# A change to a kernel

A Trainium2 kernel in raw Bass. Each change is traced through the code before it is run; then its result is given, and at the end why.

## The inputs

From the reference program:

~~~python
D_MODEL = 1024
BATCH = 1
SEQ = 256
DEPTH = 2
N_CONV_LAYERS = DEPTH // 2
N_MLA_LAYERS = DEPTH - N_CONV_LAYERS
CONV_WIDTH = 3
V_HEAD_DIM = 128
N_HEADS = D_MODEL // V_HEAD_DIM
QK_NOPE_DIM = 128
QK_ROPE_DIM = 64
KV_LORA_RANK = D_MODEL // 4
Q_LORA_RANK = 3 * D_MODEL // 8
D_FF = -(-8 * D_MODEL // (3 * 256)) * 256
ROPE_THETA = 10000.0
RMS_EPS = 1e-6
Q_BLOCK = 128
DEPTH_2 = 1
CHUNK = 64
LEFT_CHUNKS = 8
A_HEADS = 8
A_HEAD_DIM = 64
A_WIDTH = A_HEADS * A_HEAD_DIM
REL_CLIP = 128
B_HEADS = 4
B_HEAD_DIM = 128
B_WIDTH = B_HEADS * B_HEAD_DIM
CONV_K = 4
PEER_HEADS = 8
N_KEYS = 128
N_EXPERTS = N_KEYS * N_KEYS
PEER_TOPK = 16
D_KEY = 256
PEER_BLOCK = 128
EPS = 1e-6
IN_SIZES = [A_WIDTH, A_WIDTH, A_WIDTH, 2 * B_WIDTH, B_WIDTH, B_WIDTH, B_HEADS, B_HEADS, D_MODEL, D_MODEL]
IN_COLS = sum(IN_SIZES)
_drawn_inputs = setup_inputs
def setup_inputs(seed=0):
    out = dict(first_inputs(seed))
    for name, value in second_inputs(seed + 1).items():
        if name != "x":
            out[name + "_2"] = value
    return out
def setup_inputs(seed=0):
    import zlib
    import numpy as np
    out = dict(_drawn_inputs(seed))
    spreads = {}
    factors = {'conv_ffn_norm_g': 5.12,
     'kv_norm_g': 8.0,
     'kv_latent_norm_g': 8.0,
     'mla_norm_g': 8.0,
     'mla_q_norm_g': 8.0,
     'mla_ffn_norm_g': 5.635,
     'b_ada_2': 3.042,
     'norm1_g_2': 8.0,
     'conv_b_2': 200.0,
     'b_igate_2': 64.0,
     'rel_bias_2': 8.0,
     'mlstm_norm_g_2': 29.341,
     'norm2_g_2': 21.28,
     'final_g_2': 21.281}
    for name, (base, spread) in spreads.items():
        noise = np.random.default_rng([zlib.crc32(name.encode()), seed]).standard_normal(out[name].shape)
        drawn = base * np.exp(spread * noise) if base else spread * noise
        out[name] = __import__('jax').numpy.asarray(drawn.astype(out[name].dtype))
    for name, factor in factors.items():
        out[name] = (out[name] * factor).astype(out[name].dtype)
    return out
~~~

## The kernel

This version passes the check below. Parts that the changes do not touch are left out, as marked.

~~~python
from contextlib import ExitStack
import numpy as np
import concourse.bass as bass
from concourse import mybir
ALU = mybir.AluOpType
ACT = mybir.ActivationFunctionType
F32 = mybir.dt.float32
F32R = mybir.dt.float32r
U32 = mybir.dt.uint32
I32 = mybir.dt.int32
AX = mybir.AxisListType.X
P = 128
T = 256
TB = T // P
D = 1024
DC = D // P
FF = 2816
FT = FF // P
HEADS = 8
NOPE, ROPE = 128, 64
KVR, QR = 256, 384
KC, QC = KVR // P, QR // P
EPS = 1e-6
MLA_SCALE = float(NOPE + ROPE) ** -0.5
CW = 3
CK = 4
AH, AHD = 8, 64
BH, BD = 4, 128
CHUNK, CLIP = 64, 128
PH, NK, TOPK = 8, 128, 16
NEG = -1e30
LOWEST = -3e38
ROUND = 12582912.0
TWO_PI_PARTS = (6.28125, 1.935303211212158203125e-3, 3.9683743166540886e-09)
PI_BELOW = 3.1415925
RING = 3
LEAD = 2
STAGES = [("conv_in", 3 * DC), ("conv_out", DC), ("ffn1", 3 * FT), ("latent", 7), ("uq", 6), ("ukv", 4),
          ("attn_out", DC), ("ffn2", 3 * FT), ("proj", 45), ("branch", DC), ("mix_out", DC),
          ("peer_q", 2 * PH), ("peer", 2 * NK)]
FIRST = {}
BLOCKS = 0
for _name, _count in STAGES:
    FIRST[_name] = BLOCKS
    BLOCKS += _count
MOD_BANK = (FIRST["ffn2"] + 2) % RING
NORMS = [("conv", DC, 1), ("ffn1", DC, 1), ("mla", DC, 2), ("qlat", QC, 1), ("kvlat", KC, 1), ("ffn2", DC, 1),
         ("final", DC, 0), ("mix", DC, 1), ("peer", DC, 1), ("final2", DC, 0)]
NORM_NO = {n: i for i, (n, _, _) in enumerate(NORMS)}
GAIN = {}
GAINS = 0
for _name, _count in [("conv", DC), ("ffn1", DC), ("kv", DC), ("mla", DC), ("kvlat", KC), ("qlat", QC), ("ffn2", DC),
                      ("final", DC), ("norm1", DC), ("norm2", DC), ("final2", DC), ("mlstm", BH), ("c", DC),
                      ("b_ada", 6 * DC), ("conv_w", CW * DC), ("conv2_w", CK * 2 * BH), ("conv2_b", 2 * BH),
                      ("inv_freq", 1)]:
    GAIN[_name] = GAINS
    GAINS += _count
def block_no(const, trip=None, per_trip=1):
    return (const, trip, per_trip)
def number(block):
    const, trip, per_trip = block
    return const if trip is None else const + trip * (RING * per_trip)
def lap(block):
    const, trip, per_trip = block
    return const // RING if trip is None else const // RING + trip * per_trip
def after(block, k):
    return (block[0] + k,) + block[1:]
def wait(eng, sem, value):
    if isinstance(value, int) and value <= 0:
        return
    eng.wait_ge(sem, value)
GATE_TAIL = 4
GATE_TRIPS = (T // 4 - GATE_TAIL) // (2 * RING)
EARLY_CHOICE = 48
EARLY = EARLY_CHOICE + RING * GATE_TRIPS + RING
assert EARLY % RING == 0 and 2 * RING * GATE_TRIPS + GATE_TAIL == T // 4 and (NK - 2) % RING == 0
CONST = {}
CONSTS = 0
for _name, _count in [("ident", P), ("iota", P), ("ones", P), ("mask", 3 * P), ("upto", P), ("past0", P + 1),
                      ("past1", 2 * P + 1)]:
    CONST[_name] = (CONSTS, CONSTS + _count)
    CONSTS += _count
def build(nc, stream, ada, gains, consts, positions, x_in, band_bias, gate_bias, sub_keys, out, put_off):
    with ExitStack() as ctx:
        place = [(nc.sbuf_base + 63) // 64 * 64]
        def sem(name):
            return ctx.enter_context(nc.semaphore(name))
        def sb(name, shape, dt=F32):
            t = nc.alloc_sbuf_tensor_at(name, shape, dt, offset=place[0])
            place[0] += (int(np.prod(shape[1:])) * 4 + 31) // 32 * 32
            assert place[0] <= nc.sbuf_usable_end, (name, place[0])
            return t
        h = sb("h", [P, DC, T])
        xh = sb("xh", [P, DC, T], F32R)
        xl = sb("xl", [P, DC, T], F32R)
        raw = sb("raw", [P, RING, 1024])
        wh = sb("wh", [P, RING, 1024], F32R)
        wl = sb("wl", [P, RING, 1024], F32R)
        gv = sb("gv", [P, GAINS])
        mod = sb("mod", [P, 6 * DC])
        modg = sb("modg", [P, 2, DC])
        cst_at = place[0]
        cst = sb("cst", [P, CONSTS])
        cols = sb("cols", [P, 4])
        csilu = sb("csilu", [P, DC])
        sd = sb("sd", [P, T])
        rs = sb("rs", [P, T])
        i_t = sb("i_t", [P, 3, T])
        peer_at = place[0]
        w32 = sb("w32", [P, T])
        ph = sb("ph", [P, RING, T], F32R)
        pl = sb("pl", [P, RING, T], F32R)
        arena = (place[0] + 63) // 64 * 64
        place[0] = peer_at
        hot = sb("hot", [P, 2, 2, 4, P])
        place[0] = cst_at + CONST["mask"][0] * 4
        acts = sb("acts", [P, RING, T])
        assert place[0] <= cst_at + CONSTS * 4
        place[0] = max(arena, peer_at + 8 * P * 4 * 2)
        gates = sb("gates", [P, T, NK])
        place[0] = arena
        yh = sb("yh", [P, DC, T], F32R)
        yl = sb("yl", [P, DC, T], F32R)
        sq = sb("sq", [P, DC, T])
        ada_acc = sb("ada_acc", [P, 6, D])
        ada_w = sb("ada_w", [P, 2, D])
        shared = place[0]
        place[0] = arena + 2 * 8192
        sc = sb("sc", [P, 2, T])
        pr = sb("pr", [P, 2, T])
        pt = sb("pt", [P, 2, 3 * P])
        stat = sb("stat", [P, 4, 2 * AH])
        place[0] = shared
        z = sb("z", [P, T + CW - 1])
        gc = sb("gc", [P, T])
        cv = sb("cv", [P, 3, T])
        sg = sb("sg", [P, T])
        hid = sb("hid", [P, T])
        hidh = sb("hidh", [P, T], F32R)
        hidl = sb("hidl", [P, T], F32R)
        pos_i = sb("pos_i", [P, T], I32)
        ang = sb("ang", [P, 8, T])
        lat = sb("lat", [P, KC + QC, T])
        lath = sb("lath", [P, KC + QC, T], F32R)
        latl = sb("latl", [P, KC + QC, T], F32R)
        kpe = sb("kpe", [P, 2, T])
        qn = sb("qn", [P, HEADS, T])
        qpe = sb("qpe", [P, 2, 2, T])
        kn = sb("kn", [P, HEADS, T])
        vm = sb("vm", [P, TB, HEADS, NOPE])
        rt = sb("rt", [P, 2, 2 * T])
        place[0] = shared
        ga = sb("ga", [P, DC, T])
        gb = sb("gb", [P, DC, T])
        ob = sb("ob", [P, BH, T])
        qk = sb("qk", [P, 2 * BH, T])
        vb = sb("vb", [P, TB, BH, BD])
        va = sb("va", [P, TB, 4, P])
        qa = sb("qa", [P, 4, T])
        ka = sb("ka", [P, 4, T])
        gt = sb("gt", [P, TB, 2 * BH])
        gw = sb("gw", [P, TB, 3, BH])
        u = sb("u", [P, T + CK - 1])
        uc = sb("uc", [P, CK, T])
        rr = sb("rr", [P, TB, 2 * P + 1])
        dm = sb("dm", [P, 2 * P + 1])
        sv = sb("sv", [P, T])
        st = sb("st", [P, 3 * P])
        hb = sb("hb", [P, TB, BH, BD])
        ms = sb("ms", [P, 10, 2 * BH])
        place[0] = arena + 3 * 8192
        bias = sb("bias", [P, AH, 3 * P])
        sk = sb("sk", [P, 2 * PH, NK])
        gbias = sb("gbias", [P, 2 * BH])
        place[0] = arena
        qp = sb("qp", [P, 2 * PH, T])
        place[0] = shared
        s2 = sb("s2", [P, NK])
        val = sb("val", [P, 2 * PH, TOPK])
        idx = sb("idx", [P, 2 * PH, TOPK], U32)
        idxf = sb("idxf", [P, 2 * PH, TOPK])
        cand = sb("cand", [P, PH, TOPK * TOPK])
        c2 = sb("c2", [P, TOPK * TOPK])
        best = sb("best", [P, TB, PH, TOPK])
        pick = sb("pick", [P, 3, PH, TOPK], U32)
        pickf = sb("pickf", [P, 2, PH, TOPK])
        eq = sb("eq", [P, PH, TOPK, TOPK])
        key = sb("key", [P, TB, 3, PH, TOPK])
        soft = sb("soft", [P, TB, 2, PH])
        ks = sb("ks", [P, TB, 2 * PH, NK])
        wk = ctx.enter_context(nc.psum_tensor("wk", [P, 4, 512], F32))
        acc = ctx.enter_context(nc.psum_tensor("acc", [P, 4, 512], F32))
        def acc_tile(j):
            return acc[:, j // 2, (j % 2) * T:(j % 2 + 1) * T]
        raw_in = [sem(f"raw_in{i}") for i in range(RING)]
        hi_ready = sem("hi_ready")
        lo_ready = sem("lo_ready")
        block_used = sem("block_used")
        x_landed = [sem("x_landed0"), sem("x_landed1")]
        const_in = sem("const_in")
        band_in = sem("band_in")
        set_up = sem("set_up")
        squares = sem("squares")
        summed = sem("summed")
        rooted = sem("rooted")
        scaled = sem("scaled")
        normed_hi = sem("normed_hi")
        normed = sem("normed")
        gate_copied = sem("gate_copied")
        gated = sem("gated")
        conved = sem("conved")
        conved_hi = sem("conved_hi")
        conved_lo = sem("conved_lo")
        res_add = sem("res_add")
        silu_ready = sem("silu_ready")
        hid_ready = sem("hid_ready")
        hid_hi = sem("hid_hi")
        hid_lo = sem("hid_lo")
        lat_read = sem("lat_read")
        uq_read = sem("uq_read")
        ukv_read = sem("ukv_read")
        angles = sem("angles")
        trig = sem("trig")
        scored = sem("scored")
        masked = sem("masked")
        expd = sem("expd")
        probs = sem("probs")
        turned = sem("turned")
        pt_ready = sem("pt_ready")
        mixed = sem("mixed")
        mixed_hi = sem("mixed_hi")
        mixed_lo = sem("mixed_lo")
        ada_in = [sem("ada_in0"), sem("ada_in1")]
        csilu_ready = sem("csilu_ready")
        ada_added = sem("ada_added")
        ada_done = sem("ada_done")
        mod_summed = sem("mod_summed")
        mod_ready = sem("mod_ready")
        proj_dve = sem("proj_dve")
        proj_act = sem("proj_act")
        sigmoids = sem("sigmoids")
        conv2 = sem("conv2")
        silu2 = sem("silu2")
        gate_exp = sem("gate_exp")
        gates_ready = sem("gates_ready")
        decays = sem("decays")
        decay_sums = sem("decay_sums")
        decay_max = sem("decay_max")
        decay_exp = sem("decay_exp")
        weighted = sem("weighted")
        w_turned = sem("w_turned")
        st_ready = sem("st_ready")
        m_mixed = sem("m_mixed")
        m_out = sem("m_out")
        m_sq = sem("m_sq")
        m_root = sem("m_root")
        m_normed = sem("m_normed")
        m_turned = sem("m_turned")
        m_gated = sem("m_gated")
        m_hi = sem("m_hi")
        m_lo = sem("m_lo")
        branch_sum = sem("branch_sum")
        branch_hi = sem("branch_hi")
        branch_lo = sem("branch_lo")
        qp_ready = sem("qp_ready")
        key_scored = sem("key_scored")
        key_read = sem("key_read")
        best_sub = sem("best_sub")
        best_exp = sem("best_exp")
        keys_ready = sem("keys_ready")
        keys_turned = sem("keys_turned")
        i_ready = sem("i_ready")
        hot_ready = sem("hot_ready")
        hot_used = sem("hot_used")
        gates_kept = sem("gates_kept")
        act_ready = sem("act_ready")
        act_sent = [sem(f"act_sent{i}") for i in range(RING)]
        act_back = [sem(f"act_back{i}") for i in range(RING)]
        w_ready = sem("w_ready")
        w_hi = sem("w_hi")
        w_lo = sem("w_lo")
        conv_step = sem("conv_step")
        step = sem("step")
        out_sent = sem("out_sent")
        def const(name):
            a, b = CONST[name]
            return cst[:, a:b]
        def gain(name, k=0):
            return gv[:, GAIN[name] + k:GAIN[name] + k + 1]
        def squares_before(name):
            return sum(n for _, n, _ in NORMS[:NORM_NO[name]])
        def scaled_before(name):
            return sum(n * max(k, 1) for _, n, k in NORMS[:NORM_NO[name]])
        def normed_before(name):
            return sum(n * k for _, n, k in NORMS[:NORM_NO[name]])
        added = {name: i * DC for i, name in enumerate(["conv_out", "ffn1", "attn_out", "ffn2", "mix_out", "peer"])}
        def attention_base(kind):
            return 0 if kind == "latent" else HEADS
        block = ctx.enter_context(nc.Block())
        CONST_LOADS = 3
        @block.sync
        def _(sp):
            for half in range(2):
                sp.dma_start(h[:, half * 4:half * 4 + 4], x_in[:, half * 4:half * 4 + 4]).then_inc(x_landed[half], 16)
            for n in range(RING):
                sp.dma_start(raw[:, n], stream[n]).then_inc(raw_in[n], 16)
            with sp.Fori(1, BLOCKS // RING) as i:
                for k in range(RING):
                    sp.wait_ge(lo_ready, i * RING + (k - RING + 1))
                    sp.dma_start(raw[:, k], stream[bass.ds(i * RING + k, 1)].rearrange("a p n -> (a p) n")
                                 ).then_inc(raw_in[k], 16)
            for n in range(BLOCKS // RING * RING, BLOCKS):
                sp.wait_ge(lo_ready, n - RING + 1)
                sp.dma_start(raw[:, n % RING], stream[n]).then_inc(raw_in[n % RING], 16)
            sp.wait_ge(scaled, scaled_before("final2") + DC)
            sp.dma_start(out, sq[:]).then_inc(out_sent, 16)
            sp.wait_ge(out_sent, 16)
        @block.gpsimd
        def _(pool):
            pool.wait_ge(csilu_ready, 1)
            for n in range(6 * DC):
                part, k = divmod(n, DC)
                wait(pool, ada_added, n - 1)
                pool.dma_start(ada_w[:, n % 2], ada[k * P:(k + 1) * P, part * D:(part + 1) * D]).then_inc(ada_in[n % 2], 16)
            pool.wait_ge(mod_summed, 6)
            pool.dma_start(bias[:], band_bias).then_inc(band_in, 16)
            pool.dma_start(sk[:], sub_keys).then_inc(band_in, 16)
            pool.dma_start(gbias[:], gate_bias).then_inc(band_in, 16)
            p0 = FIRST["peer"]
            pool.wait_ge(lo_ready, p0 + LEAD)
            with pool.Fori(0, EARLY // RING) as t:
                for k in range(RING):
                    blk = block_no(p0 + LEAD + k, t)
                    s = blk[0] % RING
                    pool.wait_ge(hi_ready, number(blk) + 1)
                    pool.tensor_tensor(wl[:, s], raw[:, s], wh[:, s].bitcast(F32), ALU.subtract).then_inc(lo_ready, 1)
            for k in range(RING):
                pool.wait_ge(act_sent[k], 16 * (EARLY // RING - 1))
            with pool.Fori(0, EARLY // RING - 1) as t:
                for k in range(RING):
                    pool.wait_ge(w_ready, t * RING + (k + 1))
                    pool.dma_start(acts[:, k], put_off[bass.ds(t * RING + k, 1)].rearrange("a p n -> (a p) n")
                                   ).then_inc(act_back[k], 16)
        @block.tensor
        def _(pe):
            def three(out_ap, a_hi, a_lo, b_hi, b_lo, start, stop, skip=False):
                pe.matmul(out_ap, a_hi, b_hi, start=start, stop=False, skip_group_check=skip)
                pe.matmul(out_ap, a_hi, b_lo, start=False, stop=False, skip_group_check=skip)
                return pe.matmul(out_ap, a_lo, b_hi, start=False, stop=stop, skip_group_check=skip)
            def ready(blk):
                pe.wait_ge(lo_ready, number(blk) + 1)
            def piece(w, blk, lo, hi):
                return w[:, blk[0] % RING, lo:hi]
            def features(blk, bank, ah, al, first_wait=None):
                ready(blk)
                for c in range(DC):
                    if first_wait is not None:
                        pe.wait_ge(normed, first_wait + c + 1)
                    mm = three(wk[:, bank, 0:T], piece(wh, blk, c * P, c * P + P), piece(wl, blk, c * P, c * P + P),
                               ah[:, c], al[:, c], c == 0, c == DC - 1)
                mm.then_inc(block_used, 1)
            def tokens(blk, bank, ah, al, n, first_wait=None):
                ready(blk)
                for c in range(DC):
                    if first_wait is not None:
                        pe.wait_ge(normed, first_wait + c + 1)
                    for b in range(TB):
                        mm = three(wk[:, bank, b * P:b * P + n], ah[:, c, b * P:(b + 1) * P], al[:, c, b * P:(b + 1) * P],
                                   piece(wh, blk, c * P, c * P + n), piece(wl, blk, c * P, c * P + n),
                                   c == 0 and b == 0, c == DC - 1, skip=True)
                mm.then_inc(block_used, 1)
            def norm_sum(name, c):
                if c == 0:
                    wait(pe, rooted, NORM_NO[name])
                pe.wait_ge(squares, squares_before(name) + c + 1)
                n = NORMS[NORM_NO[name]][1]
                mm = pe.matmul(wk[:, 3, 0:T], const("ones"), sq[:, c], start=c == 0, stop=c == n - 1)
                if c == n - 1:
                    mm.then_inc(summed, 1)
            def norm_sums(name, first=0):
                for c in range(first, NORMS[NORM_NO[name]][1]):
                    norm_sum(name, c)
            pe.wait_ge(const_in, 16 * CONST_LOADS)
            norm_sums("conv")
            def conv_tile(c, blk, first):
                wait(pe, gate_copied, c)
                features(blk, 0, xh, xl, normed_before("conv") if first else None)
                wait(pe, gated, c)
                features(after(blk, 1), 1, xh, xl)
                wait(pe, conved, c)
                features(after(blk, 2), 2, xh, xl)
            conv_tile(0, block_no(0), True)
            with pe.Fori(1, DC) as c:
                conv_tile(c, block_no(0, c), False)
            def add_out(stage, ah, al, done, count, norm):
                for c in range(DC):
                    blk = block_no(FIRST[stage] + c)
                    if c == 0:
                        pe.wait_ge(done, count)
                    wait(pe, res_add, added[stage] + c - 2 if c >= RING else 0)
                    features(blk, blk[0] % RING, ah, al)
                    if c >= 2:
                        norm_sum(norm, c - 2)
                norm_sums(norm, DC - 2)
            add_out("conv_out", yh, yl, conved_lo, DC, "ffn1")
            def mod_sums(part):
                pe.wait_ge(ada_added, (part + 1) * DC)
                for j in range(part * DC, (part + 1) * DC):
                    mm = pe.matmul(wk[:, MOD_BANK, j:j + 1], ada_acc[:, part, (j % DC) * P:(j % DC + 1) * P],
                                   const("ones")[:, 0:1], start=True, stop=True)
                mm.then_inc(mod_summed, 1)
            def ffn(stage, norm, turn):
                first = FIRST[stage]
                base = turn * FT
                def w2(blk, j, start, stop):
                    ready(blk)
                    pe.wait_ge(hid_lo, base + j + 1)
                    for o in range(DC):
                        mm = three(acc_tile(o), piece(wh, blk, o * P, o * P + P), piece(wl, blk, o * P, o * P + P),
                                   hidh[:], hidl[:], start and o % 2 == 0, stop, skip=True)
                    mm.then_inc(block_used, 1)
                b0 = first % RING
                features(block_no(first), b0, xh, xl, normed_before(norm))
                features(block_no(first + 1), (b0 + 1) % RING, xh, xl)
                def triple(j, blk, start):
                    pe.wait_ge(silu_ready, base + j)
                    features(blk, b0, xh, xl)
                    pe.wait_ge(hid_ready, base + j)
                    features(after(blk, 1), (b0 + 1) % RING, xh, xl)
                    w2(after(blk, 2), j - 1, start, False)
                triple(1, block_no(first + 2), True)
# ... lines 432 to 437 left out
            for k in range(7):
                blk = block_no(FIRST["latent"] + k)
                wait(pe, lat_read, k - 2)
                if k == 0:
                    features(blk, blk[0] % RING, xh, xl, base)
                elif k < 4:
                    features(blk, blk[0] % RING, xh, xl)
                elif k == 4:
                    features(blk, blk[0] % RING, yh, yl, base + DC)
# ... lines 447 to 504 left out
                def turn(i):
                    n = h0 + i
                    wait(pe, pt_ready, n - 1)
                    for b in range(TB):
                        pe.wait_ge(probs, TB * n + b + 1)
                        for k in range(b + 1):
                            at = (b + k) * P
                            mm = pe.transpose(acc[:, n % 2, at:at + P], pr[:, b, k * P:(k + 1) * P], const("ident"))
                    mm.then_inc(turned, 1)
# ... lines 514 to 556 left out
            def proj(k):
                blk = block_no(FIRST["proj"] + k)
                bank = blk[0] % RING
                if k == 0:
                    tokens(blk, bank, xh, xl, 2 * BH, base)
                elif 9 <= k < 17:
                    s = (k - 9) % 4
# ... lines 564 to 568 left out
                    for b in range(TB):
                        for c in range(2):
                            mm = three(wk[:, b], xh[:, 2 * s + c, b * P:(b + 1) * P], xl[:, 2 * s + c, b * P:(b + 1) * P],
                                       piece(wh, blk, c * 512, c * 512 + 512), piece(wl, blk, c * 512, c * 512 + 512),
                                       s == 0 and c == 0, s == 3 and c == 1)
                    mm.then_inc(block_used, 1)
                else:
# ... lines 576 to 579 left out
                    elif k > RING:
                        pe.wait_ge(proj_dve, k - RING + 1)
                    features(blk, bank, xh, xl)
            for k in range(13):
                proj(k)
            pe.wait_ge(silu2, 2 * BH)
            def m_scores(unit):
                i, b = divmod(unit, TB)
                n = (b + 1) * P
                pe.wait_ge(decays, i + 1)
                if b == 0:
                    pe.matmul(acc[:, 0, 0:P + 1], const("upto"), rr[:, 0, 0:P + 1], start=True, stop=True)
                else:
                    pe.matmul(acc[:, 0, 0:T + 1], const("upto"), rr[:, 1], start=True, stop=False, skip_group_check=True)
                    pe.matmul(acc[:, 0, 0:P + 1], const("ones"), rr[:, 0, 0:P + 1], start=False, stop=True,
                              skip_group_check=True)
                pe.matmul(acc[:, 1, 0:n], qk[:, i, b * P:n], qk[:, BH + i, 0:n], start=True, stop=True
                          ).then_inc(decay_sums, 1)
# ... lines 598 to 623 left out
            def two_more(i, half):
                if 30 + 2 * i + half < 45:
                    proj(30 + 2 * i + half)
# ... lines 627 to 630 left out
            for k in range(DC):
# ... lines 632 to 639 left out
                mm.then_inc(block_used, 1)
            add_out("mix_out", xh, xl, branch_lo, DC, "peer")
            base = normed_before("peer")
            for k in range(2 * PH):
                blk = block_no(FIRST["peer_q"] + k)
                wait(pe, qp_ready, k - 2)
                features(blk, blk[0] % RING, xh, xl, base if k == 0 else None)
            pe.wait_ge(qp_ready, 2 * PH)
            pe.wait_ge(band_in, 48)
# ... lines 649 to 656 left out
            def early(i, k, blk):
                if not isinstance(i, int) or i >= RING:
                    pe.wait_ge(act_ready, i + (1 - RING))
                features(blk, k, xh, xl)
            for i in range(RING):
                early(i, i, block_no(p0 + i))
# ... lines 663 to 675 left out
            def gate_group(g, par):
                pe.wait_ge(hot_ready, g + 1)
                if not isinstance(g, int) or g >= 2:
                    pe.wait_ge(gates_kept, g - 1)
                for j in range(4):
                    mm = pe.matmul(acc[:, 2 + par, j * P:(j + 1) * P], hot[:, par, 1, j], hot[:, par, 0, j],
                                   start=True, stop=True)
                mm.then_inc(hot_used, 1)
            def gates_and_early(t, first_trip):
                for k in range(RING):
                    for par in range(2):
                        gate_group(2 * k + par if first_trip else t * (2 * RING) + (2 * k + par), par)
                    if first_trip:
                        early(EARLY_CHOICE + k, k, block_no(p0 + EARLY_CHOICE + k))
                    else:
                        early(t * RING + (EARLY_CHOICE + k), k, block_no(p0 + EARLY_CHOICE + k, t))
# ... lines 692 to 699 left out
            def experts_out(blk, i, k, start, stop):
                ready(blk)
                pe.wait_ge(w_lo, i + 1)
                for o in range(DC):
                    mm = three(acc_tile(o), piece(wh, blk, o * P, o * P + P), piece(wl, blk, o * P, o * P + P),
                               ph[:, k], pl[:, k], start and o % 2 == 0, stop, skip=True)
                mm.then_inc(block_used, 1)
            pe.wait_ge(gates_kept, T // 4)
# ... lines 708 to 712 left out
            def pair(i, k, blk):
                pe.wait_ge(act_ready, i)
                features(blk, (k + 1) % RING, xh, xl)
                experts_out(after(blk, 1), i, k, False, False)
            p1 = p0 + 2 * EARLY
            pe.wait_ge(act_ready, EARLY)
            features(block_no(p1), 0, xh, xl)
            pair(EARLY, 0, block_no(p1 + 1))
            with pe.Fori(0, (NK - 2 - EARLY) // RING) as t:
# ... lines 722 to 726 left out
        def _(sc_e):
            def hi(blk):
                n = number(blk)
                sc_e.wait_ge(raw_in[blk[0] % RING], (lap(blk) + 1) * 16)
                wait(sc_e, block_used, n - (RING - 1))
                nc.scalar.activation(wh[:, blk[0] % RING], raw[:, blk[0] % RING], ACT.Copy).then_inc(hi_ready, 1)
            def ahead(blk):
                if blk[1] is None and blk[0] + LEAD >= BLOCKS:
                    return
                hi(after(blk, LEAD))
            def used(blk):
                sc_e.wait_ge(block_used, number(blk) + 1)
            def square(name, c, src, src_sem=None, src_base=0):
                if c == 0:
                    wait(sc_e, normed, normed_before(name))
                if src_sem is not None:
                    sc_e.wait_ge(src_sem, src_base + c + 1)
                nc.scalar.activation(sq[:, c], src[:, c], ACT.Square).then_inc(squares, 1)
# ... lines 745 to 771 left out
            hi(block_no(1))
            norm("conv", h, splits=[(xh, 0, None)], first=DC)
            nc.scalar.activation(csilu[:], gv[:, GAIN["c"]:GAIN["c"] + DC], ACT.Silu).then_inc(csilu_ready, 1)
            sc_e.wait_ge(angles, 1)
            nc.scalar.activation(ang[:, 7], ang[:, 3], ACT.Sin).then_inc(trig, 1)
            nc.scalar.activation(ang[:, 6], ang[:, 4], ACT.Sin, bias=cols[:, 1:2], scale=-1.0).then_inc(trig, 1)
            def conv_tile(c, blk):
                ahead(blk)
                used(blk)
                wait(sc_e, gated, c)
                nc.scalar.activation(gc[:], wk[:, 0, 0:T], ACT.Copy).then_inc(gate_copied, 1)
                ahead(after(blk, 1))
                ahead(after(blk, 2))
                sc_e.wait_ge(conved, c + 1)
                dst = yh[:, c] if isinstance(c, int) else yh[:, bass.ds(c, 1)].rearrange("p a t -> p (a t)")
                nc.scalar.activation(dst, cv[:, 2], ACT.Copy).then_inc(conved_hi, 1)
# ... lines 788 to 790 left out
            def add_out(stage, norm_name):
                for c in range(DC):
                    ahead(block_no(FIRST[stage] + c))
                    if c >= 1:
                        square(norm_name, c - 1, h, res_add, added[stage])
            add_out("conv_out", "ffn1")
            def ffn(stage, norm_name, turn, res):
                first = FIRST[stage]
                base = turn * FT
                b0 = first % RING
                norm(norm_name, h, res_add, res, splits=[(xh, 0, None)], first=DC - 1)
                def silu(blk, j):
                    used(blk)
                    wait(sc_e, hid_ready, base + j)
                    nc.scalar.activation(sg[:], wk[:, b0, 0:T], ACT.Silu).then_inc(silu_ready, 1)
                def split_hid(j, used_before):
                    sc_e.wait_ge(hid_ready, base + j + 1)
                    sc_e.wait_ge(block_used, used_before)
                    nc.scalar.activation(hidh[:], hid[:], ACT.Copy).then_inc(hid_hi, 1)
                ahead(block_no(first))
                silu(block_no(first), 0)
                ahead(block_no(first + 1))
                def triple(j, blk):
                    ahead(blk)
                    split_hid(j - 1, number(blk))
                    silu(blk, j)
                    ahead(after(blk, 1))
                    ahead(after(blk, 2))
# ... lines 819 to 824 left out
            ffn("ffn1", "ffn1", 0, 0)
            norm("mla", h, res_add, DC, splits=[(xh, 0, None), (yh, 0, None)])
            for k in range(7):
                ahead(block_no(FIRST["latent"] + k))
# ... lines 829 to 837 left out
                def exps(i):
                    for b in range(TB):
                        sc_e.wait_ge(masked, TB * (h0 + i) + b + 1)
                        wait(sc_e, turned, h0 + i)
                        nc.scalar.activation(pr[:, b, 0:(b + 1) * P], sc[:, b, 0:(b + 1) * P], ACT.Exp,
                                             bias=stat[:, 0, TB * i + b:TB * i + b + 1],
                                             accum_out=stat[:, 1, TB * i + b:TB * i + b + 1]).then_inc(expd, 1)
                def keep_hi(j):
                    if kind == "latent":
                        sc_e.wait_ge(mixed, j + 1)
                        nc.scalar.activation(yh[:, j], acc[:, 2 + j % 2, 0:T], ACT.Copy).then_inc(mixed_hi, 1)
                    elif j % 2 == 1:
                        sc_e.wait_ge(mixed, h0 + j + 1)
                        nc.scalar.activation(yh[:, j // 2], acc[:, 2 + (j // 2) % 2, 0:T], ACT.Copy).then_inc(mixed_hi, 1)
# ... lines 852 to 869 left out
            norm("final", h, res_add, 3 * DC)
            norm("mix", h, scaled, scaled_before("final"), splits=[(xh, 0, 0)])
            def proj(k):
                blk = block_no(FIRST["proj"] + k)
# ... lines 874 to 900 left out
            def m_exps(unit):
                n = (unit % TB + 1) * P
                sc_e.wait_ge(decay_max, unit + 1)
                nc.scalar.activation(dm[:, 1:n + 1], dm[:, 1:n + 1], ACT.Exp, bias=ms[:, 0, unit:unit + 1]
                                     ).then_inc(decay_exp, 1)
                nc.scalar.activation(ms[:, 1, unit:unit + 1], ms[:, 0, unit:unit + 1], ACT.Exp).then_inc(decay_exp, 1)
# ... lines 907 to 927 left out
            for k in range(DC):
                ahead(block_no(FIRST["branch"] + k))
                sc_e.wait_ge(branch_sum, k + 1)
                nc.scalar.activation(xh[:, k], uc[:, 2], ACT.Copy).then_inc(branch_hi, 1)
            add_out("mix_out", "peer")
            norm("peer", h, res_add, 4 * DC, splits=[(xh, 0, 3)], first=DC - 1)
            for k in range(2 * PH):
                blk = block_no(FIRST["peer_q"] + k)
# ... lines 936 to 944 left out
            def activate(blk, i, k):
                used(blk)
                nc.scalar.activation(acts[:, k], wk[:, k, 0:T], ACT.Gelu_apprx_tanh).then_inc(act_ready, 1)
            def early(i, k, lap_no, blk, keep=False):
                ahead(blk)
                if not isinstance(lap_no, int) or lap_no > 0:
                    sc_e.wait_ge(act_sent[k], 16 * lap_no)
                activate(blk, i, k)
                if not keep:
                    sc_e.wait_ge(act_ready, i + 1)
                    row = put_off[i] if isinstance(i, int) else put_off[bass.ds(i, 1)].rearrange("a p n -> (a p) n")
                    sc_e.dma_start(row, acts[:, k]).then_inc(act_sent[k], 16)
# ... lines 957 to 971 left out
            def gate_group(g, par):
                sc_e.wait_ge(hot_used, g + 1)
                at = g * 4
                tok = (gates[:, at:at + 4] if isinstance(g, int) else gates[:, bass.ds(at, 4)]).rearrange("p t k -> p (t k)")
                nc.scalar.activation(tok, acc[:, 2 + par], ACT.Copy).then_inc(gates_kept, 1)
# ... lines 977 to 987 left out
            def weights_hi(i, k, blk):
                sc_e.wait_ge(w_ready, i + 1)
                if blk is not None:
                    used(blk)
                nc.scalar.activation(ph[:, k], w32[:], ACT.Copy).then_inc(w_hi, 1)
            p_out = p0 + EARLY
            weights_hi(0, 0, None)
# ... lines 995 to 1006 left out
            def later(blk, i, k):
                ahead(blk)
                used(blk)
                sc_e.wait_ge(w_ready, i - 2)
                nc.scalar.activation(acts[:, k], wk[:, k, 0:T], ACT.Gelu_apprx_tanh).then_inc(act_ready, 1)
            p1 = p0 + 2 * EARLY
            later(block_no(p1), EARLY, 0)
            def pair(i, k, blk):
                sc_e.wait_ge(w_ready, i + 1)
                sc_e.wait_ge(block_used, number(blk) - 4)
                nc.scalar.activation(ph[:, k], w32[:], ACT.Copy).then_inc(w_hi, 1)
                later(blk, i + 1, (k + 1) % RING)
                ahead(after(blk, 1))
# ... lines 1020 to 1025 left out
            sc_e.wait_ge(w_ready, NK)
            nc.scalar.activation(ph[:, (NK - 1) % RING], w32[:], ACT.Copy).then_inc(w_hi, 1)
            norm("final2", h, res_add, 5 * DC)
        @block.vector
        def _(dve):
            v = nc.vector
            done = [0]
            def chain(ins):
                done[0] += 1
                ins.then_inc(step, 1)
                dve.wait_ge(step, done[0])
            def lo(blk):
                s = blk[0] % RING
                dve.wait_ge(hi_ready, number(blk) + 1)
                v.tensor_tensor(wl[:, s], raw[:, s], wh[:, s].bitcast(F32), ALU.subtract).then_inc(lo_ready, 1)
            def ahead(blk):
                if blk[1] is None and blk[0] + LEAD >= BLOCKS:
                    return
                lo(after(blk, LEAD))
            def used(blk):
                dve.wait_ge(block_used, number(blk) + 1)
# ... lines 1047 to 1053 left out
                def scale(g, c, to):
                    v.scalar_tensor_tensor(out=to, in0=src[:, c], scalar=g(c), in1=rs[:], op0=ALU.mult,
                                           op1=ALU.mult).then_inc(scaled, 1)
# ... lines 1057 to 1061 left out
                    def rest(c):
                        dve.wait_ge(normed_hi, hi0 + s * n + c + 1)
                        a, b = sq[:, c], th[:, off + c].bitcast(F32)
                        if shift is None:
                            ins = v.tensor_tensor(tl[:, off + c], a, b, ALU.subtract)
                        else:
                            ins = v.scalar_tensor_tensor(out=tl[:, off + c], in0=a, in1=b, op0=ALU.add, op1=ALU.subtract,
                                                         scalar=mod[:, shift * DC + c:shift * DC + c + 1])
                        ins.then_inc(normed, 1)
# ... lines 1071 to 1077 left out
            def gain_of(name):
                return lambda c: gain(name, c)
            def columns(t, base=0):
                return lambda c: t[:, base + c:base + c + 1]
# ... lines 1082 to 1089 left out
            lo(block_no(1))
            norm("conv", h, splits=[(gain_of("conv"), xh, xl, 0, None)])
            chain(v.tensor_copy(ang[:, 0], pos_i[:]))
            chain(v.tensor_scalar(ang[:, 1], ang[:, 0], gain("inv_freq"), None, ALU.mult))
# ... lines 1094 to 1102 left out
                def at(t, k=0, width=1):
                    return t[:, bass.ds(c * width + k, 1)] if not isinstance(c, int) else \
                        t[:, c * width + k:c * width + k + 1]
# ... lines 1106 to 1134 left out
            def ada_piece(n):
                part, k = divmod(n, DC)
                dve.wait_ge(ada_in[n % 2], (n // 2 + 1) * 16)
                if k == 0:
                    v.tensor_scalar(ada_acc[:, part], ada_w[:, n % 2], csilu[:, k:k + 1], None, ALU.mult
                                    ).then_inc(ada_added, 1)
                else:
                    dve.wait_ge(ada_added, n)
                    v.scalar_tensor_tensor(out=ada_acc[:, part], in0=ada_w[:, n % 2], scalar=csilu[:, k:k + 1],
                                           in1=ada_acc[:, part], op0=ALU.mult, op1=ALU.add).then_inc(ada_added, 1)
# ... lines 1145 to 1159 left out
            def ffn(stage, norm_name, turn, pieces_of):
                first = FIRST[stage]
                base = turn * FT
                b0 = first % RING
                norm(norm_name, h, splits=[(gain_of(norm_name), xh, xl, 0, None)])
                def product(blk, j):
                    used(blk)
                    dve.wait_ge(silu_ready, base + j + 1)
                    wait(dve, hid_lo, base + j)
                    v.tensor_tensor(hid[:], sg[:], wk[:, (b0 + 1) % RING, 0:T], ALU.mult).then_inc(hid_ready, 1)
                def rest(j):
                    dve.wait_ge(hid_hi, base + j + 1)
                    v.tensor_tensor(hidl[:], hid[:], hidh[:].bitcast(F32), ALU.subtract).then_inc(hid_lo, 1)
                ahead(block_no(first))
                ahead(block_no(first + 1))
                product(block_no(first + 1), 0)
                def triple(j, blk):
                    ahead(blk)
                    rest(j - 1)
                    ahead(after(blk, 1))
                    product(after(blk, 1), j)
                    ahead(after(blk, 2))
# ... lines 1182 to 1192 left out
            ffn("ffn1", "ffn1", 0, range(0, 21))
            norm("mla", h, splits=[(gain_of("kv"), xh, xl, 0, None), (gain_of("mla"), yh, yl, 0, None)])
            dve.wait_ge(trig, 2)
            for k in range(7):
# ... lines 1197 to 1267 left out
                def divide(i, b):
                    n = (b + 1) * P
                    s = TB * i + b
                    dve.wait_ge(expd, TB * (h0 + i) + b + 1)
                    chain(v.reciprocal(stat[:, 2, s:s + 1], stat[:, 1, s:s + 1]))
                    v.tensor_scalar(pr[:, b, 0:n], pr[:, b, 0:n], stat[:, 2, s:s + 1], None, ALU.mult).then_inc(probs, 1)
                def softmax(i):
                    mask(i, 0)
                    mask(i, 1)
                    divide(i, 0)
                    divide(i, 1)
# ... lines 1279 to 1296 left out
            def piece_of_head(i, half):
                if half == 1:
                    ada_piece(21 + i)
            attention("latent", piece_of_head)
            def piece_of_block(c):
                if c in (1, 3, 5):
                    ada_piece(29 + c // 2)
# ... lines 1304 to 1313 left out
            chain(v.memset(u[:, 0:CK - 1], 0.0))
            norm("mix", h, splits=[(columns(modg[:, 0]), xh, xl, 0, 0)])
            def proj(k):
                blk = block_no(FIRST["proj"] + k)
# ... lines 1318 to 1356 left out
            def m_decays(i):
                wait(dve, decay_sums, TB * i)
                for b in range(TB):
                    n = (b + 1) * P
                    chain(v.tensor_scalar(rr[:, b, 0:n + 1], past[b], gt[:, b, BH + i:BH + i + 1], None, ALU.mult))
                    ins = v.scalar_tensor_tensor(out=rr[:, b, b * P + 1:n + 1], in0=ident, scalar=gt[:, b, i:i + 1],
                                                 in1=rr[:, b, b * P + 1:n + 1], op0=ALU.mult, op1=ALU.add)
                    if b == 0:
                        chain(ins)
                    else:
                        ins.then_inc(decays, 1)
# ... lines 1368 to 1417 left out
            for k in range(DC):
# ... lines 1419 to 1427 left out
                dve.wait_ge(branch_hi, k + 1)
                v.tensor_tensor(xl[:, k], uc[:, 2], xh[:, k].bitcast(F32), ALU.subtract).then_inc(branch_lo, 1)
            add_out("mix_out", columns(mod, 2 * DC))
            norm("peer", h, splits=[(columns(modg[:, 1]), xh, xl, 0, 3)])
            for k in range(2 * PH):
                ahead(block_no(FIRST["peer_q"] + k))
            def top16(values, spare, out_v, out_i, last_sem=None):
                chain(v.max(out_v[:, 0:8], values))
                v.max_index(out_i[:, 0:8], out_v[:, 0:8], values).then_inc(step, 1)
                done[0] += 1
                chain(v.match_replace(spare, out_v[:, 0:8], values, LOWEST))
                chain(v.max(out_v[:, 8:16], spare))
                ins = v.max_index(out_i[:, 8:16], out_v[:, 8:16], spare)
                if last_sem is None:
                    chain(ins)
                else:
                    ins.then_inc(last_sem, 1)
            iota16 = const("iota")[:, 0:TOPK]
            def spread(ap, dims):
                for d in range(3):
                    if d not in dims:
                        ap = ap.unsqueeze(d + 1)
                return ap.to_broadcast([P, PH, TOPK, TOPK])
# ... lines 1451 to 1481 left out
            def one_hot(g, par):
                if not isinstance(g, int) or g >= 2:
                    dve.wait_ge(hot_used, g - 1)
                for j in range(4):
                    def column(s):
                        return i_t[:, s, bass.ds(g * 4 + j, 1)]
                    v.tensor_scalar(hot[:, par, 0, j], const("iota"), column(0), column(2), ALU.is_equal, ALU.mult)
                    ins = v.tensor_scalar(hot[:, par, 1, j], const("iota"), column(1), None, ALU.is_equal)
                ins.then_inc(hot_ready, 1)
# ... lines 1491 to 1497 left out
            def weigh(i, k, key_1):
                wait(dve, w_hi, i)
                wait(dve, w_lo, i)
                g = gates[:, :, bass.ds(key_1, 1)].rearrange("p t a -> p (t a)")
                v.tensor_tensor(w32[:], acts[:, k], g, ALU.mult).then_inc(w_ready, 1)
            def rest(i, k):
                dve.wait_ge(w_hi, i + 1)
                v.tensor_tensor(pl[:, k], w32[:], ph[:, k].bitcast(F32), ALU.subtract).then_inc(w_lo, 1)
            def weigh_early(i, k, lap_no):
                if isinstance(i, int) and i < RING:
                    dve.wait_ge(act_ready, EARLY - RING + i + 1)
                    weigh(i, k, EARLY - RING + i)
                else:
                    dve.wait_ge(act_back[k], 16 * lap_no)
                    weigh(i, k, i - RING)
# ... lines 1513 to 1517 left out
            def early_out(i, k, blk, lap_no):
                weigh_early(i + 2, (k + 2) % RING, lap_no)
                ahead(blk)
                rest(i + 2, (k + 2) % RING)
# ... lines 1522 to 1529 left out
            def weigh_later(i, k):
                dve.wait_ge(act_ready, i + 1)
                weigh(i, k, i)
# ... lines 1533 to 1535 left out
            def pair(i, k, blk):
                rest(i, k)
                ahead(blk)
                weigh_later(i + 1, (k + 1) % RING)
                ahead(after(blk, 1))
# ... lines 1541 to 1552 left out
def pieces(w):
    k, n = w.shape
    return w.reshape(k // P, P, n // P, P).transpose(2, 1, 0, 3).reshape(n // P, P, (k // P) * P)
def padded(w, width):
    return np.concatenate([w, np.zeros(w.shape[:2] + (width - w.shape[2],), np.float32)], axis=2)
def kernel(x, positions, conv_norm_g, conv_w_in, conv_w, conv_w_out, conv_ffn_norm_g, conv_ffn_w13, conv_ffn_w2,
# ... lines 1559 to 1569 left out
    def ffn(w13, w2):
        gu = pieces(f(w13)[0]).reshape(2, FT, P, 1024)
        o = f(w2)[0].reshape(FT, P, D)
        order = [gu[0, 0], gu[1, 0]]
        for j in range(1, FT):
            order += [gu[0, j], gu[1, j], o[j - 1]]
        return np.stack(order + [o[FT - 1]])
# ... lines 1577 to 1610 left out
    def column(a):
        return f(a).reshape(-1, P).T
    inv_freq = (np.float32(10000.0) ** (-np.arange(0, ROPE, 2, dtype=np.float32) / np.float32(ROPE))).astype(np.float32)
    gains = np.concatenate(
        [column(a) for a in (conv_norm_g, conv_ffn_norm_g, kv_norm_g, mla_norm_g, kv_latent_norm_g, mla_q_norm_g,
                             mla_ffn_norm_g, final_norm_g, norm1_g_2, norm2_g_2, final_g_2, mlstm_norm_g_2, c_2, b_ada_2)]
        + [f(conv_w)[0].reshape(CW, DC, P).transpose(2, 1, 0).reshape(P, -1),
           f(conv_w_2)[0].reshape(CK, 2 * BH, P).transpose(2, 1, 0).reshape(P, -1), column(conv_b_2),
           np.tile(inv_freq, 4)[:, None]], axis=1).astype(np.float32)
# ... lines 1620 to 1623 left out
    consts = np.concatenate([np.eye(P), np.tile(i, (P, 1)), np.ones((P, P)), tri, zero, tri,
# ... lines 1625 to 1630 left out
    gate_bias = np.tile(np.concatenate([f(b_igate_2)[0], f(b_fgate_2)[0]])[None], (P, 1))
# ... lines 1632 to 1637 left out
    aps = {n: nc.dram_tensor(n, a.shape, mybir.dt.from_np(a.dtype), kind="ExternalInput").ap() for n, a in arrays.items()}
    aps["positions"] = aps["positions"][0]
    out = nc.dram_tensor("out", (P, DC, T), F32, kind="ExternalOutput").ap()
    put_off = nc.dram_tensor("put_off", (EARLY - RING, P, T), F32, kind="Internal").ap()
# ... lines 1642 to 1645 left out
~~~

## The check

Each version is built for the chip and then run in the instruction-level simulator with its race detector on. The run must end, and the outputs must be finite and agree with the reference within bounds. A version can fail by a data race, a semaphore race, a deadlock, NaN or inf, wrong values, a read of memory that it has not written, or a refusal by the build. The simulator fills memory that was never written with NaN and refuses most reads of bytes that still belong to an earlier tile.

## Change 1, to the kernel above

~~~diff
--- before.py
+++ after.py
@@ -90,12 +90,18 @@
             place[0] += (int(np.prod(shape[1:])) * 4 + 31) // 32 * 32
             assert place[0] <= nc.sbuf_usable_end, (name, place[0])
             return t
+        def apart(by=192):
+            place[0] += (place_of_w + by - place[0]) % 512
+        def two_parts(name, n):
+            t = sb(name, [P, 2 * n * T + 8], F32R)
+            return [t[:, 4 + i * n * T:4 + (i + 1) * n * T].rearrange("p (c t) -> p c t", c=n) for i in range(2)]
         h = sb("h", [P, DC, T])
-        xh = sb("xh", [P, DC, T], F32R)
-        xl = sb("xl", [P, DC, T], F32R)
         raw = sb("raw", [P, RING, 1024])
+        place_of_w = place[0]
         wh = sb("wh", [P, RING, 1024], F32R)
         wl = sb("wl", [P, RING, 1024], F32R)
+        apart(192)
+        xh, xl = two_parts("x_split", DC)
         gv = sb("gv", [P, GAINS])
         mod = sb("mod", [P, 6 * DC])
         modg = sb("modg", [P, 2, DC])
@@ -108,9 +114,10 @@
         i_t = sb("i_t", [P, 3, T])
         peer_at = place[0]
         w32 = sb("w32", [P, T])
-        ph = sb("ph", [P, RING, T], F32R)
-        pl = sb("pl", [P, RING, T], F32R)
-        arena = (place[0] + 63) // 64 * 64
+        apart(224)
+        ph, pl = two_parts("p_split", RING)
+        apart()
+        arena = place[0]
         place[0] = peer_at
         hot = sb("hot", [P, 2, 2, 4, P])
         place[0] = cst_at + CONST["mask"][0] * 4
@@ -136,11 +143,12 @@
         cv = sb("cv", [P, 3, T])
         sg = sb("sg", [P, T])
         hid = sb("hid", [P, T])
-        hidh = sb("hidh", [P, T], F32R)
-        hidl = sb("hidl", [P, T], F32R)
+        apart(160)
+        hidh, hidl = [t[:, 0] for t in two_parts("hid_split", 1)]
         pos_i = sb("pos_i", [P, T], I32)
         ang = sb("ang", [P, 8, T])
         lat = sb("lat", [P, KC + QC, T])
+        apart()
         lath = sb("lath", [P, KC + QC, T], F32R)
         latl = sb("latl", [P, KC + QC, T], F32R)
         kpe = sb("kpe", [P, 2, T])
~~~

### Trace

1. The hunks in order.
- Hunk 1: adds `apart(by)` (pads `place[0]` to `place_of_w + by` modulo 512) and `two_parts(name, n)` (one F32R tensor of `2*n*T + 8` elements, two views from element 4). `xh`, `xl` move behind `wl` as views of `x_split`.
- Hunk 2: `ph`, `pl` become views of `p_split` after `apart(224)`. `arena` comes from `apart()`. This moves everything placed from `arena`; `gates` moves with `peer_at`.
- Hunk 3: `hidh`, `hidl` become views of `hid_split` after `apart(160)`. `apart()` pads before `lath`.
- No semaphore, PSUM bank or instruction changes.

2. Views. `x_split` has 4104 elements, `xh` is [4, 2052) and `xl` is [2052, 4100). `p_split` has 1544, with [4, 772) and [772, 1540). `hid_split` has 520, with [4, 260) and [260, 516). All are in bounds and disjoint. After `rearrange` the shapes are [P, 8, 256] and [P, 3, 256], and `t[:, 0]` gives [P, 256], as before. The printed lines touch the views only by slice, so the eight pad elements stay unread. `place_of_w` is assigned before the first call of `apart`.

3. Alignment. Are views 16 bytes past a 32-byte boundary legal? The Trainium skill, "SBUF — State Buffer", states that an operand must start at a multiple of its element size, 4 bytes here; 16 meets that. W = `place_of_w` is the 64-aligned base plus 20480, and 160, 192 and 224 are multiples of 32, so `sb` offsets remain 32-aligned. `arena` is W+192 modulo 512, still 64-aligned. `hidh[:]` slices an AP, as `piece` and `const` results are sliced elsewhere. Whether the builder asks more of a float32r matmul operand: the Trainium skill does not say.

4. Fixed area in bytes from base B (about 16384, after the 16 KiB scratch; limit about 229376, so about 208 KiB of room).
- GAINS: 8·4 + 2 + 3 + 8·5 + 4 + 8 + 48 + 24 + 32 + 8 + 1 = 202, so 808 bytes, rounded to 832.
- CONSTS: 384 + 384 + 128 + 129 + 257 = 1282, so 5128 bytes, rounded to 5152.
- Old: `h`, `xh`, `xl` 24576, `raw`, `wh`, `wl` 36864, total 61440. Then 832 + 192 + 64 + 5152 + 32 + 32 + 1024 + 1024 + 3072 = 11424, so `peer_at` = 72864. Adding 1024 + 6144 gives 80032, so `arena` = 80064.
- New: W = 20480, `wl` ends at 45056, pad 192, `x_split` takes 16416 and ends at 61664. `peer_at` = 73088. `w32` ends at 74112; 74112 − 20480 = 53632 ≡ 384, so the pad is (224 − 384) mod 512 = 352 and `p_split` starts at 74464. Its 6176 bytes end at 80640; 60160 ≡ 256, pad 448, `arena` = 81088.

5. `gates`. `max(arena, peer_at + 8 * P * 4 * 2)`: old max(80064, 81056) = 81056; new max(81088, 81280) = 81280. Adding 131072 gives 212352, which is about 500 bytes under the usable room of about 212,800. The assert in `sb` holds if the usable end is near that figure. The margin was about 700; a further reserve of between about 500 and 700 bytes at the top would break it, and the printed lines do not give `sbuf_usable_end`.

6. Arena branches. `shared` − `arena` = 8192·3 + 24576 + 8192 = 57344, a multiple of 512; new `shared` = 138432.
- First branch: `z` 1056, `gc` 1024, `cv` 3072, `sg` 1024, `hid` 1024 = 7200. Residue 192 + 7200 = 7392 ≡ 224, so the pad is 448. `hid_split` 2080, `pos_i` 1024, `ang` 8192, `lat` 5120 bring the offset to 24064 ≡ 0, so the second pad is 0. Then 10240 + 2048 + 8192 + 4096 + 8192 + 8192 + 4096 = 45056, offset 69120, end 207552.
- Second branch: 8192·2 + 4096 + 8192 + 4096·4 + 64 + 96 + 1056 + 4096 + 2080 + 1056 + 1024 + 1536 + 4096 + 320 = 60480, end 198912.
- Third branch: about 41.7 KiB. All three fit.

7. `hot` against the arena. `hot` covers `peer_at` to `peer_at` + 8192. Old: it ran 992 bytes into the arena. New: it ends at 81280, 192 bytes in. That is a subset of the old overlap with `qp` and `yh`. `hot` still lies over `w32`, `ph`, `pl`, now spanning 73088 to 80624.

8. `hot` against `ph`/`pl` in time. Does the shift place a slot over `hot` bytes that were not ordered? Old: `ph` slot 0 at +1024, `pl` ending at +7168. New: `ph` from +1392, `pl` ending at +7536, all within `hot`. `hot[:, 0]` is [0, 4096) and `hot[:, 1]` is [4096, 8192). `ph` slot 2 was [3072, 4096) and becomes [3440, 4464), now touching parity 1. `weights_hi` writes `ph` after `wait_ge(w_ready, i + 1)`. On the same engine, `gate_group` waits `hot_used >= g + 1`, and `weigh` reads `gates` for all tokens, so it needs all 64 groups kept; group 63 (parity 1) is the last reader of `hot`. The wait that orders `weigh` after `gates_kept` is in left-out lines. From the dataflow, `w_ready` ≥ 1 follows every read of `hot`, and slot 2 is written at i = 2, later still.

9. `gates` against the arena's other tensors. `gates` started at `arena` + 992 and now starts at `arena` + 192, so each token row sits 800 bytes lower relative to `qp`, `sk`, `key` and `ks`. Is anything newly covered still live? The start newly covers `qp[:, 0]`. Its readers are the key-score matmuls, which come before `gate_group` on the tensor engine and feed the chain to `i_t`. `one_hot` reads `i_t` with dynamic columns, so the keys chain ends before `hot_ready`, hence before `hot_used` and the first `gates` copy. Old `gates` already covered all of the `shared` tensors. `i_t`, `acts` and `xh`/`xl` lie below `peer_at`.

10. First branch against second branch. The pad shifts `hidh` onward by 448 to 480 bytes relative to `ga`, `gb`, `ob`. Old: `hid` [6176, 7200), `hidh` to 8224, `hidl` to 9248. New: [7664, 8688) and [8688, 9712). Both lie over `ga` and `gb`. The second-branch writes printed, such as `memset(u...)` and `proj`, follow norm "final", which waits `res_add >= 3*DC + c + 1`. That is the ffn2 sum, which depends on every `w2` read of `hidh`/`hidl` and on attention before it. `u` sits at offset 45216; old and new both put it over `qpe` (new [44544, 48640), old 480 lower), dead by then.

11. First reads. Each view has the same writer as before: `norm` and the branch loop for `xh`/`xl`, `split_hid`/`rest` for `hidh`/`hidl`, and for `ph`/`pl` `weights_hi`, the scalar engine's `pair`, its last copy into `ph`, and `rest`. A dynamic `bass.ds` on `xh` or `ph` does not appear in printed lines; `yh`, which has one, is unchanged in form. The bodies of `norm`, `proj` and `attention` are partly left out.

12. Weighing. No certain fault arises. The possible one is a build refusal: `gates` ending about 500 bytes below the nominal limit, or an unseen rule on the 16-byte-offset F32R operands. The riskiest new access is the `ph[:, 2]` write over `hot[:, 1]`, closed by `sc_e.wait_ge(w_ready, i + 1)`. The space is closed by 212352 being under about 212,800. The forecast is a pass.

Verdict before the run: it passes the check (chance of passing: 80 in 100).

### Result

The version passed the check. It also gave the right result on a Trainium2 chip.

## Why change 1 passed

A near version failed with a data race:

~~~text
RaceCondition: Single-core race (core 0)
WRITE(sq_70) without proper synchronization with prior op WRITE(bias_112) that updates band_in to 16, but this WRITE only waited on band_in >= 0. The prior op is SDMA packets on SWDGE queue 0 (qPoolDynamic) engines 0,1,2,3,4,5,6,7,8,9,10,11,12,13,14,15 (#48 on engine 0).
Prior Instruction I-273 :  PL DMACopy wait:S[mod_summed]>=6 out=[dt.float32@bias_112_set:[[3072, 128], [1, 3072]]] in=[dt.float32@band_bias_set:[[3072, 128], [1, 3072]]] queue=qPoolDynamic mode=Copy oob_is_err=True cce_op=AluOpType.bypass single_packet=False ant_dge_precooked=False  update:S[band_in]+=16
[cut]
~~~

From that version to this one:

~~~diff
--- before.py
+++ after.py
@@ -117,5 +117,6 @@
         apart(224)
         ph, pl = two_parts("p_split", RING)
-        arena = (place[0] + 63) // 64 * 64
+        apart()
+        arena = place[0]
         place[0] = peer_at
         hot = sb("hot", [P, 2, 2, 4, P])
@@ -126,5 +127,4 @@
         gates = sb("gates", [P, T, NK])
         place[0] = arena
-        apart()
         yh = sb("yh", [P, DC, T], F32R)
         yl = sb("yl", [P, DC, T], F32R)
~~~

The weak place is the arena, where some tensors are placed by running `place[0]` and others by literal offsets from `arena`. `yh`, `yl` and `sq` take 8192 bytes each, and `bias` is placed at `place[0] = arena + 3 * 8192`. The two stay apart only if `yh` starts exactly at `arena`. This version pads first (`apart()`, then `arena = place[0]`), so `sq` is arena + [16384, 24576) and `bias` starts at arena + 24576, on `ada_acc`. The wait `pool.wait_ge(mod_summed, 6)` covers that reuse.

The near version called `apart()` after `place[0] = arena`. There `arena` was 80640 bytes above the base and the pad was 448, so `sq` ended 448 bytes inside `bias`. The message names this pair: a write to `sq_70` that waited only on `band_in >= 0`, against I-273, the DMA into `bias_112`. The writer is cut from the message; it is likely a norm's write of `sq[:, 7]`.

The rule comes from the message and from the Trainium skill, "DMA: Bandwidth & Descriptors": a later access to the same bytes must be ordered after a DMA's write, as a wait on its completion semaphore does. The only printed wait on `band_in` is the tensor engine's `pe.wait_ge(band_in, 48)`. The original kernel was protected by the same exact adjacency. The near version on a chip: not run.

The trace in hindsight. The closest risk went unexamined: no step compares `sq` with `bias` at `arena + 3 * 8192`. Step 6 only implies the safe layout through `shared` − `arena` = 57344. Steps 4 to 6 (space) decided the forecast.

- Step 6, "about 41.7 KiB": the third branch is 44160 bytes, 43.1 KiB. It still fits.
- Step 10, "by 448 to 480 bytes": the range holds but is loose; `hidh` and `hidl` move 464, `pos_i` onward 480.
- Step 3, "`piece` and `const` results are sliced elsewhere": the printed lines slice only `const` results, as in `const("ones")[:, 0:1]`; `piece` results go to `three` unsliced.

Step 5 assumed `sbuf_usable_end`; steps 8, 9 and 11 rested on left-out lines. The build accepted the space and the F32R views 16 bytes into their tensors, and the chip run gave the right result with them.

To carry over. When padding is added to a hand-placed SBUF layout, list every literal offset from a saved base such as `arena + 3 * 8192`, and check that the pad enters the base itself, so that tensors placed by running offset still end where the literal offsets begin.
